# A change to a kernel

A Trainium2 kernel in raw Bass. Each change is traced through the code before it is run; then its result is given, and at the end why.

## The inputs

From the reference program:

~~~python
D_MODEL = 1024
BATCH = 1
SEQ = 1024
DEPTH = 2
CTX_LEN = 256
GRID_W = 64
SWA_HEADS = 4
SWA_KV_HEADS = 2
SWA_HEAD_DIM = 64
SWA_WINDOW = 128
SWA_BLOCK = 128
DN_HEADS = 4
DN_HEAD_DIM = 64
DN_CONV = 5
DN_CHUNK = 64
RET_HEADS = 4
RET_QK_DIM = 32
RET_V_DIM = 64
RET_CHUNK = 64
MLA_HEADS = 4
MLA_Q_RANK = 256
MLA_KV_RANK = 128
MLA_NOPE_DIM = 64
MLA_ROPE_DIM = 32
MLA_V_DIM = 64
MLA_BLOCK = 128
D_FF = 4 * D_MODEL
ROPE_BASE = 10000.0
NORM_EPS = 1e-6
LN_EPS = 1e-5
DEEPNORM_ALPHA = (2 * DEPTH) ** 0.25
DEEPNORM_BETA = (8 * DEPTH) ** -0.25
SWA_Q = SWA_HEADS * SWA_HEAD_DIM
SWA_KV = SWA_KV_HEADS * SWA_HEAD_DIM
DN_W = DN_HEADS * DN_HEAD_DIM
RET_QK = RET_HEADS * RET_QK_DIM
RET_V = RET_HEADS * RET_V_DIM
MLA_OUT = MLA_HEADS * MLA_V_DIM
MIX_WIDTH = SWA_Q + DN_W + RET_V + MLA_OUT
IN_SPLITS = (SWA_Q, SWA_KV, SWA_KV, 3 * DN_W, DN_W, 4 * DN_HEADS, RET_QK, RET_QK, RET_V, RET_V,
             MLA_Q_RANK, MLA_KV_RANK, MLA_ROPE_DIM)
IN_WIDTH = sum(IN_SPLITS)
~~~

The reference program's inputs, by name, type and shape:

~~~text
x: float32 [1, 1024, 1024]
c: float32 [1, 1024]
ctx: float32 [1, 256, 1024]
c_ctx: float32 [1024]
ada_w: float32 [2, 1024, 6144]
ada_b: float32 [2, 6144]
w_in: float32 [2, 1024, 2736]
swa_sink: float32 [2, 4]
dn_conv_w: float32 [2, 5, 768]
dn_a_log: float32 [2, 2, 4]
dn_dt_bias: float32 [2, 2, 4]
dn_norm_g: float32 [2, 64]
ret_log1m_gamma: float32 [2, 2, 4]
ret_norm_g: float32 [2, 256]
mla_q_norm: float32 [2, 256]
mla_w_uq: float32 [2, 256, 384]
mla_kv_norm: float32 [2, 128]
mla_w_ukv: float32 [2, 128, 512]
w_out: float32 [2, 1024, 1024]
ln1_g: float32 [2, 1024]
ln1_b: float32 [2, 1024]
w_ff1: float32 [2, 1024, 4096]
w_ff2: float32 [2, 4096, 1024]
ln2_g: float32 [2, 1024]
ln2_b: float32 [2, 1024]
~~~

## The kernel

This version passes the check below. Parts that the changes do not touch are left out, as marked.

~~~python
from contextlib import ExitStack, contextmanager
import numpy as np
import concourse.bass as bass
from concourse import mybir
ALU = mybir.AluOpType
ACT = mybir.ActivationFunctionType
AX = mybir.AxisListType
F32 = mybir.dt.float32
F32R = mybir.dt.float32r
P = 128
DM = 1024
KT = DM // P
NCTX, NLAT = 256, 1024
NTOK = NCTX + NLAT
NT = NTOK // P
# ... lines 16 to 18 left out
H = 4
CW = 512
FG = 8
FW = 4 * DM // FG
# ... lines 23 to 27 left out
LEVELS = 5
# ... lines 29 to 42 left out
def chunk_params():
    at, out = 0, {}
# ... lines 45 to 51 left out
def rope_tables():
# ... lines 53 to 55 left out
    row, col = (pos // GRID_W).astype(f), (pos % GRID_W).astype(f)
    angs = []
    for dim in (64, None, 32):
        if dim is None:
            angs.append(pos.astype(f)[:, None] * freqs(32))
        else:
            inv = freqs(dim // 2)
# ... lines 63 to 89 left out
    for lv in range(LEVELS):
        same = (c >> (lv + 1)) == (s >> (lv + 1))
# ... lines 92 to 111 left out
        self.e, self.name, self.sems, self.book = eng, name, sems, book
        self.seen, self.at = {}, {}
        self.i, self.times, self.loops, self.n, self.base, self.phase = None, 1, 0, 0, 0, 0
    def nth(self, name, k=1, per=0):
        v = self.seen.get(name, 0) + k
        return v + self.i * per if per and self.i is not None else v
    def passed(self, name, n):
        self.seen[name] = self.seen.get(name, 0) + n
    def tally(self, name, n=1):
        key = (self.phase, name)
        self.book["new"][key] = self.book["new"].get(key, 0) + n * self.times
        return n
# ... lines 124 to 147 left out
        for name, per in signals:
# ... lines 149 to 175 left out
def build(nc, d, book):
    with ExitStack() as ctx:
        sb = lambda name, shape: ctx.enter_context(nc.sbuf_tensor(name, shape, F32))
        ps = ctx.enter_context(nc.psum_tensor("ps", [P, 8, 512], F32))
        sems = {n: ctx.enter_context(nc.semaphore(n)) for n in SEM_NAMES}
# ... lines 181 to 183 left out
        cst, at = {}, 0
        for n_, w_ in cshape.items():
            cst[n_] = consts[:, at:at + w_]
            at += w_
        ident, ones = cst["ident"], cst["ones"]
        two = lambda n_: cst[n_].rearrange("p (a b) -> p a b", a=2)
# ... lines 190 to 199 left out
        with ExitStack() as once:
            Xn, Hn, Yn, ring, temp = (once.enter_context(nc.sbuf_tensor(n, s_, F32)) for n, s_ in shapes.items())
        Xn_r, Hn_r, Yn_r, ring_r, temp_r = (ctx.enter_context(nc.sbuf_tensor(n + "_parts", s_, F32R)) for n, s_ in shapes.items())
# ... lines 203 to 207 left out
        def cut(region, base, *shape):
            n = int(np.prod(shape))
            ap = region[:, base:base + n]
            if len(shape) == 2:
                ap = ap.rearrange("p (a b) -> p a b", a=shape[0])
            if len(shape) == 3:
                ap = ap.rearrange("p (a b c) -> p a b c", a=shape[0], b=shape[1])
            return ap, base + n
# ... lines 216 to 256 left out
        for _ in range(3):
# ... lines 258 to 278 left out
        r_kzs, g2 = cut(Yn, g1, 2, NTOK)
        assert g2 <= 6 * NTOK
        r_decay, h0 = cut(temp, 0, 2, H, P)
        r_qs, _ = cut(temp, 0, 2, 2, P)
# ... lines 283 to 289 left out
        PADDED = NTOK + 8
# ... lines 291 to 306 left out
        cv_y, _ = cut(Yn, 2 * NTOK, PADDED - 4)
        ringf = ring[:].rearrange("p a b -> p (a b)")
        n_sq, l1 = cut(ringf, 0, 4, NTOK)
        n_sel = ringf[:, l1:l1 + 641]
        n_gather, l2 = cut(ringf, l1, 4, 32)
        n_widen, l2 = cut(ringf, l2, 4, P)
        n_eps, l3 = cut(ringf, l2, 1)
        n_root, l4 = cut(ringf, l3, 320)
        assert l4 <= 2 * KT * CW
        sc, y0, r0_ = [], 2 * NTOK, 0
# ... lines 317 to 324 stand in the diff
                half_, r0_ = cut(ringf, r0_, LEVELS, P)
                b["atm"].append(half_)
            for n_ in ("at", "qkd"):
                b[n_] = []
                for _ in range(2):
                    half_, r0_ = cut(ringf, r0_, H, P)
                    b[n_].append(half_)
                if q_ == 0:
                    third, spare = cut(Hn, spare, H, P)
                    b[n_].append(third)
            for n_ in ("kt", "vn", "r"):
                b[n_], y0 = cut(Yn, y0, 256)
            b["o"], y0 = cut(Yn, y0, H, 64)
            b["ex"], spare = cut(Hn, spare, H, P)
            b["S"], spare = cut(Hn, spare, 2, P)
            b["kept"], spare = cut(Hn, spare, 256)
            sc.append(b)
        assert y0 <= 4 * NTOK and r0_ <= 8192 and gap <= j1 + PADDED - 4 and spare <= KT * NTOK
        H_hi, _ = cut(temp_r, 0, KT, NTOK)
        H_lo, _ = cut(Hn_r, 0, KT, NTOK)
        G_hi, _ = cut(Xn_r, 0, KT, NTOK)
        Y_lo, _ = cut(Yn_r, 0, KT, NTOK)
# ... lines 347 to 353 left out
        ln_r, _ = cut(temp, 2048, 3, 512)
        squares, _ = cut(temp, 0, KT, NTOK)
# ... lines 356 to 393 left out
        def swa_plan(L):
# ... lines 395 to 404 left out
            plan = [(what, n_, 0) for n_ in range(3) for what in ("scores", "soft")]
# ... lines 406 to 439 left out
        def latent_ada(L):
            at_ = {}
            for c in range(len(ADA_WITH[L])):
                for step, what in enumerate((("rows", 2 * c), ("rows", 2 * c + 1), ("cond", c))):
                    at_[5 * c + 2 + step if c else (-2, -1, 1)[step]] = what
# ... lines 445 to 462 left out
        def scan_plan():
            both = lambda what, s_, lv=0: [(what, s_, 0, lv), (what, s_, 1, lv)]
            one = lambda what, s_, q, lv=0: [(what, s_, q, lv)] if 0 <= s_ < NT else []
            part = lambda what, s_, q, heads=range(H): [i_ for h in heads for i_ in one(what, s_, q, h)]
            plan = []
            for q in range(2):
                plan += one("gsum", 0, q)
            for q in range(2):
# ... lines 471 to 494 stand in the diff
                plan += both(what, NT - 1)
            return plan
        blocks32 = [slice(32 * n_, 32 * n_ + 32) for n_ in range(4)]
        blocks64 = [slice(0, 64), slice(64, P)]
        def pair_of(q, c):
            return (2 * c, 2 * c + 1) if q == 0 else (2 * c + 1, 2 * c)
        def kept_back(q):
# ... lines 502 to 537 left out
        def _(sp):
# ... lines 539 to 558 left out
            for L in range(DEPTH):
# ... lines 560 to 572 left out
                if L:
                    for c, (lo, hi) in enumerate(SEGMENTS[1:]):
                        for b in range(2):
                            ks = slice(4 * b, 4 * b + 4)
                            sp.wait_ge(sems["ln_out"], 2 * (c + 1) + b + 1)
                            sp.dma_start(d["kept"][:, ks, lo - NCTX:hi - NCTX], X[:, ks, lo:hi]).then_inc(sems[f"x_part_{2 * c + b}"], 16)
# ... lines 579 to 583 left out
                else:
                    for n_ in range(4):
                        sp.wait_ge(sems[f"x_part_{n_}"], x_saved(n_))
                    sp.dma_start(X[:, :, NCTX:NTOK], d["kept"]).then_inc(sems["x_back"], 16)
# ... lines 588 to 610 left out
        def _(pe):
# ... lines 612 to 626 left out
            def channel_product(bank, w, j, x, lo, hi, between={}):
# ... lines 628 to 633 left out
                m.then_inc(sems["prod"], tally("prod"))
            def first_product(w, lo, hi):
# ... lines 636 to 645 left out
                m.then_inc(sems["prod"], tally("prod"))
# ... lines 647 to 663 left out
            def ada_turn(bank):
                pe.wait_ge(sems["ada_kept"], state["rows"])
                for s_ in range(2):
                    kept = chunk_at(state["chunk"] - 2 + s_)[:, 0:512]
# ... lines 668 to 723 left out
            def latent_attention(L):
# ... lines 725 to 727 left out
                def scores(n_, part):
                    t, h = units[n_]
                    base, main, tail = latent_scores(n_, t)
# ... lines 731 to 760 left out
                def weigh(n_):
# ... lines 762 to 764 left out
                    for c in range(first[n_], first[n_ + 1]):
                        _, k0, k1 = chunks[c]
                        pe.wait_ge(sems["pT_act"], nth("pT_act", c + 1))
                        for k in range(k0, k1):
                            half_ = slice(64 * (k % 2), 64 * (k % 2) + 64)
# ... lines 770 to 794 left out
            def swa_attention(L):
                units, chunks, first, plan = swa_plan(L)
                group = [slice(0, 64), slice(64, 128)]
                flat = [ps[:, 2 * g:2 * g + 2, :].rearrange("p a b -> p (a b)") for g in range(2)]
# ... lines 799 to 944 left out
            def dn_norm():
# ... lines 946 to 965 left out
                for x_, j in enumerate(NORM_ORDER):
# ... lines 967 to 970 left out
                    for s_, (lo, hi) in enumerate(norm_segments):
                        m = pe.matmul(ps[32 * s_:32 * s_ + 32, 0, 0:320], n_gather[:, j, :], n_sq[:, j, lo:hi], start=(x_ == 0), stop=(x_ == 3),
                                      skip_group_check=True)
# ... lines 974 to 987 left out
                for q in range(2):
                    m = pe.matmul(ps[:, 5, (2 + q) * P:(3 + q) * P], lg, tri[:, q, :], start=True, stop=True, skip_group_check=True)
                m.then_inc(sems["dn_gate_mm"], tally("dn_gate_mm"))
                turns(2, 6, range(2, NT // 2))
            def dn_scan():
                of = lambda h: slice(h * 64, (h + 1) * 64)
                of32 = lambda h, at_=0: slice(at_ + h * 32, at_ + (h + 1) * 32)
                for what, s_, q, lv in scan_plan():
                    b, tile, back = sc[q], scan_tiles[s_][q], kept_back(q)
                    at_, qkd, atm, inv = b["at"][s_ % back], b["qkd"][s_ % back], b["atm"][s_ % 2], b["inv"]
                    cols = slice(tile * P, (tile + 1) * P)
                    pair, prod, tail = ps[:, q, :], ps[:, 2 + q, :], ps[:, 4 + q, :]
                    have, off = blocks64[q], blocks64[1 - q]
                    if what == "gsum":
# ... lines 1002 to 1005 left out
                        for e in range(2):
                            for g, bank in enumerate(scan_banks(s_, q)):
                                rows, at_row = blocks64[g], 32 * (2 * g + e) + gate_col(q, tile)
                                m = pe.matmul(ps[:, bank, e * P:(e + 1) * P], ident[rows, at_row:at_row + 1].broadcast_to([64, P]), g_row[rows, q, :],
                                              start=True, stop=True, skip_group_check=True)
                        m.then_inc(sems[f"u_g{q}"], tally(f"u_g{q}"))
                    if what == "gram":
# ... lines 1013 to 1017 left out
                        m.then_inc(sems[f"u_gram{q}"], tally(f"u_gram{q}"))
                    if what == "pk":
                        pe.wait_ge(sems[f"u_kq{q}"], nth(f"u_kq{q}", 2 * s_ + 2))
                        for r in blocks32:
                            m = pe.matmul(ps[r, scan_banks(s_, q)[0], 0:P], ident[r, r], at_[r, :, r], start=True, stop=True, skip_group_check=True)
                        m.then_inc(sems[f"u_pk{q}"], tally(f"u_pk{q}"))
                    if what == "seed":
                        pe.wait_ge(sems[f"u_start{q}"], nth(f"u_start{q}", s_ + 1))
# ... lines 1026 to 1047 stand in the diff
                            for r in blocks32:
                                upper = atm[r, 0, of32(h)] if lv == 1 else b["upper"][r, h, :]
                                m = pe.matmul(pair[r, of32(h)], upper, b["step"][r, h, :], start=False, stop=(lv == 4), skip_group_check=True)
                        m.then_inc(sems[f"u_umm{q}"], tally(f"u_umm{q}"))
                    if what == "a":
                        for q_ in range(2):
                            pe.wait_ge(sems[f"u_lower{q_}"], nth(f"u_lower{q_}", 4 * s_ + 4))
                            for h in range(H):
# ... lines 1056 to 1062 stand in the diff
                        for q_ in range(2):
                            pe.wait_ge(sems[f"u_upper{q_}"], nth(f"u_upper{q_}", 4 * s_ + 4))
# ... lines 1065 to 1071 stand in the diff
                        if s_:
                            pe.wait_ge(sems[f"u_tv{q}"], nth(f"u_tv{q}", 4 * s_))
                        else:
                            pe.wait_ge(sems["u_packed1"], nth("u_packed1", 1))
                        for a_ in (1, 0):
                            for j in range(2):
                                m = pe.matmul(tail[:, 256 * a_ + j * P:256 * a_ + (j + 1) * P], raw[:, 2 * a_ + j, cols], b["S"][:, j, :],
                                              start=True, stop=True, skip_group_check=True)
                        m.then_inc(sems[f"u_tmm{q}"], tally(f"u_tmm{q}"))
                    if what == "x1":
                        pe.wait_ge(sems[f"u_r{q}"], nth(f"u_r{q}", s_ + 1))
                        pe.wait_ge(sems[f"u_inv{q}"], nth(f"u_inv{q}", (2 - q) * (s_ + 1)))
                        for h in range(H):
                            m = pe.matmul(tail[have, of(h)], inv[have, h, :], b["r"][have, of(h)], start=True, stop=True, skip_group_check=True)
                        m.then_inc(sems[f"u_tmm{q}"], tally(f"u_tmm{q}"))
                    if what == "off":
                        pe.wait_ge(sems[f"u_x1{q}"], nth(f"u_x1{q}", s_ + 1))
                        for h in range(H):
                            m = pe.matmul(tail[off, 256 + h * 64:320 + h * 64], at_[have, h, off], b["vn"][have, of(h)], start=True, stop=True, skip_group_check=True)
                        m.then_inc(sems[f"u_tmm{q}"], tally(f"u_tmm{q}"))
                    if what == "x2":
                        pe.wait_ge(sems[f"u_tv{q}"], nth(f"u_tv{q}", 4 * s_ + 2))
                        for h in range(H):
                            m = pe.matmul(tail[off, of(h)], inv[off, h, :], b["r"][off, of(h)], start=True, stop=True, skip_group_check=True)
                        m.then_inc(sems[f"u_tmm{q}"], tally(f"u_tmm{q}"))
                    if what == "tail":
                        pe.wait_ge(sems[f"u_tv{q}"], nth(f"u_tv{q}", 4 * s_ + 3))
                        pe.wait_ge(sems[f"u_kt{q}"], nth(f"u_kt{q}", s_ + 1))
                        for h in range(H):
                            pe.matmul(tail[blocks64[h % 2], (h // 2) * 64:(h // 2 + 1) * 64], b["kt"][:, of(h)], b["vn"][:, of(h)],
                                      start=True, stop=True, skip_group_check=True)
                        pe.wait_ge(sems[f"u_mask{q}"], nth(f"u_mask{q}", s_ + 1))
                        for h in range(H):
                            m = pe.matmul(tail[:, 256 + h * 64:320 + h * 64], qkd[:, h, :], b["vn"][:, of(h)],
                                          start=True, stop=True, skip_group_check=True)
# ... lines 1107 to 1131 left out
            def project_out(L):
# ... lines 1133 to 1137 left out
                for c in range(1, len(cols) if L == 0 else 0):
                    wide = cols[c - 1][1] - cols[c - 1][0] == 512
# ... lines 1140 to 1155 left out
            def mlp(L):
# ... lines 1157 to 1169 left out
                def down_half(s, per, ready):
# ... lines 1171 to 1173 left out
                    for j in range(4):
                        for c, (lo, hi) in enumerate(cols):
# ... lines 1176 to 1179 left out
                            product(4 + n_ % 4, w, j, (U_hi, U_lo), FW // P, lo, hi).then_inc(sems["prod"], tally("prod"))
# ... lines 1181 to 1183 left out
                for n_, (c, s, j) in enumerate(order):
# ... lines 1185 to 1190 left out
                    product(n_ % 4, up_weights(s), j, (H_hi, H_lo), KT, *cols[c], hooks.get(n_, {})).then_inc(sems["prod"], tally("prod"))
# ... lines 1192 to 1198 left out
                with ln.loop(FG - 2, [("relu", up), ("hidden", up), ("evac_dve", down), ("split", 4)]):
                    n_ = 0
                    for s in range(2):
                        pe.wait_ge(sems["split"], nth("split", s + 1, 4))
                        for j in range(2):
                            for lo, hi in cols:
                                if n_ >= 4:
                                    pe.wait_ge(sems["relu"], nth("relu", n_ - 3, up))
                                product(n_ % 4, up_weights(s), j, (H_hi, H_lo), KT, lo, hi).then_inc(sems["prod"], tally("prod"))
# ... lines 1208 to 1212 left out
                for s in range(2):
                    pe.wait_ge(sems["split"], nth("split", s + 1))
                    for j in range(2):
                        for lo, hi in cols:
                            if n_ >= 4:
                                pe.wait_ge(sems["relu"], nth("relu", n_ - 3))
                            product(n_ % 4, up_weights(s), j, (H_hi, H_lo), KT, lo, hi).then_inc(sems["prod"], tally("prod"))
# ... lines 1220 to 1229 left out
                for n_, (j, lo, hi) in enumerate(down_order(L)):
# ... lines 1231 to 1238 left out
                    product(4 + n_ % 4, w, j % 4, (U_hi, U_lo), FW // P, lo, hi, hooks.get((j, lo, hi), {})).then_inc(sems["prod"], tally("prod"))
# ... lines 1240 to 1285 left out
        def _(act):
# ... lines 1287 to 1290 left out
            kept = {"n": 0}
            def flat(ap):
                return ap.rearrange("p a b -> p (a b)")
            def silu_conditions():
                A(flat(cc_tanh), flat(cc), ACT.Tanh, scale=0.5).then_inc(sems["silu_c"], 1)
            def ada_keep(bank):
                c, j = kept["n"] // 2, kept["n"] % 2
                act.wait_ge(sems["ada_rows"], kept["n"] + 1)
                A(chunk_at(ADA_AT[c] + j)[:, 0:512], ps[:, bank, :], ACT.Copy).then_inc(sems["ada_kept"], 1)
                kept["n"] += 1
            n_high = {"n": 0}
            def split_high():
                n_ = HALF_AT[n_high["n"]]
                n_high["n"] += 1
                raw_, hi_, _ = half_views(n_)
                act.wait_ge(*chunk_signal(n_))
                A(hi_, raw_, ACT.Copy).then_inc(sems["w_high"], 1)
            def split_high_part(b):
                n_ = HALF_AT[n_high["n"]]
                n_high["n"] += b
                raw_, hi_, _ = half_views(n_)
# ... lines 1312 to 1342 left out
            def mla_item(i):
# ... lines 1344 to 1360 left out
                if NT <= x < 2 * NT:
# ... lines 1362 to 1365 left out
                    A(m_v[:, x - NT, :].rearrange("p (h c) -> p h c", h=H), up[:, :, 64:128], ACT.Copy).then_inc(sems["up_v"], tally("up_v"))
# ... lines 1367 to 1371 left out
            def swa_attention(L):
                units, chunks, first, plan = swa_plan(L)
                for what, n_, ci in plan:
                    t, j = units[n_]
                    n_k = len(swa_keys(t)[0])
                    if what == "soft":
                        pair = swa_pair(n_)
# ... lines 1379 to 1393 left out
            def latent_attention(L):
# ... lines 1395 to 1407 left out
                def turned(c):
                    _, k0, k1 = chunks[c]
# ... lines 1410 to 1464 left out
            def retention():
                for i in range(3 * NT + 3):
# ... lines 1467 to 1472 left out
                    if NT <= u < 2 * NT:
                        A(r_v[:, u % NT, :], ps[:, u % 2, 0:256], ACT.Copy).then_inc(sems["z_sb"], tally("z_sb"))
# ... lines 1475 to 1480 left out
                    if 0 <= v < NT:
                        act.wait_ge(sems["qkT_mm"], nth("qkT_mm", v + 1))
                        A(r_qkT[:, 0, tile_cols(v)], ps[:, 2, 0:P], ACT.Copy, scale=float(32 ** -0.5))
                        A(r_qkT[:, 1, tile_cols(v)], ps[:, 2, P:2 * P], ACT.Copy).then_inc(sems["qkT_sb"], tally("qkT_sb"))
# ... lines 1485 to 1496 left out
            def dn_project():
# ... lines 1498 to 1502 left out
                for j in range(6):
                    for n_ in range(3 * j, 3 * j + 3):
                        if n_ % 2 == 0:
                            lo, hi = SEGMENTS[n_ % 3]
                            act.wait_ge(sems["prod"], nth("prod", n_ + 1 - 2))
                            if n_ in (6, 12):
                                act.sem_inc(sems["half_free"], 1)
                            off = 2 if lo < NCTX else 6
                            A(raw[:, j, lo + off:hi + off], ps[:, n_ % 4, 0:hi - lo], ACT.Copy).then_inc(sems["evac_act"], tally("evac_act"))
# ... lines 1512 to 1516 left out
                for t in range(NT):
# ... lines 1518 to 1520 left out
                    A(d_z[:, t, :], ps[:, 4 + t % 2, 0:256], ACT.Copy).then_inc(sems["z_sb"], tally("z_sb"))
                ln.passed("c_y", 6)
                ln.passed("z_mm", NT)
            def dn_norm():
                ab = d_ab.rearrange("p t (q a h) -> p t q a h", q=2, a=2)
                def turned(c):
# ... lines 1527 to 1532 left out
                    A(out, ps[:, bank, :].rearrange("p (t c) -> p t c", t=2), ACT.Copy, scale=scale).then_inc(sems["qkT_sb"], tally("qkT_sb"))
# ... lines 1534 to 1548 left out
                A(flat(d_w), flat(d_w), ACT.Ln).then_inc(sems["dn_gates2"], tally("dn_gates2"))
# ... lines 1550 to 1552 left out
                A(flat(g_row), ps[:, 5, 2 * P:4 * P], ACT.Copy)
# ... lines 1554 to 1556 left out
            def dn_scan():
                hd32 = lambda ap: ap.rearrange("p (h c) -> p h c", h=H)
                for what, s_, q, lv in scan_plan():
                    b, tile = sc[q], scan_tiles[s_][q]
                    have = blocks64[q]
                    if what == "arg":
                        if lv == 0:
# ... lines 1564 to 1567 left out
                        m = A(b["ex"][:, lv, :], ps[:, scan_banks(s_, q)[lv // 2], (lv % 2) * P:(lv % 2 + 1) * P], ACT.Relu,
                              bias=g_tok[:, lv, at_col:at_col + 1], scale=-1.0)
                        if lv == H - 1:
                            m.then_inc(sems[f"u_decay{q}"], tally(f"u_decay{q}"))
                    if what == "exp":
                        act.wait_ge(sems[f"u_decay{q}"], nth(f"u_decay{q}", 2 * s_ + 1))
                        A(flat(b["ex"]), flat(b["ex"]), ACT.Exp, scale=-1.0).then_inc(sems[f"u_decay{q}"], tally(f"u_decay{q}"))
                    if what == "pk":
                        act.wait_ge(sems[f"u_pk{q}"], nth(f"u_pk{q}", s_ + 1))
                        if s_:
                            act.wait_ge(sems[f"u_staged{q}"], nth(f"u_staged{q}", 2 * s_))
                        A(flat(b["pk"]), ps[:, scan_banks(s_, q)[0], 0:P], ACT.Copy).then_inc(sems[f"u_packed{q}"], tally(f"u_packed{q}"))
                    if what == "y":
                        act.wait_ge(sems[f"u_ymm{q}"], nth(f"u_ymm{q}", 4 * s_ + lv))
# ... lines 1582 to 1588 stand in the diff
                    if what == "b":
                        act.wait_ge(sems["u_lmm0"], nth("u_lmm0", 2 * s_ + 2))
                        for q_ in range(2):
                            act.wait_ge(sems[f"u_wide{q_}"], nth(f"u_wide{q_}", s_ + 1))
# ... lines 1593 to 1599 stand in the diff
                        A(b["vn"][have], ps[have, 4 + q, 0:256], ACT.Copy, scale=-1.0).then_inc(sems[f"u_x1{q}"], tally(f"u_x1{q}"))
            def gate(g_, L):
                lo, hi = tokens(L)[0]
                sq = flat(g_["sq"])
                for c in range(2):
                    n_ = NT * 128
                    A(sq[:, c * n_:(c + 1) * n_], g_["o"][:, c * n_:(c + 1) * n_], ACT.Square).then_inc(sems["sq_done"], tally("sq_done"))
                A(flat(g_["th"]), flat(g_["z"]), ACT.Tanh, scale=0.5).then_inc(sems["g_tanh"], tally("g_tanh"))
# ... lines 1608 to 1611 left out
                for c in range(NT // 2):
                    if c == 3:
# ... lines 1614 to 1616 left out
                        for k in (4, 0):
                            A(H_hi[:, k:k + 4, lo:hi], Y[:, k:k + 4, lo:hi], ACT.Copy).then_inc(sems["h_high"], tally("h_high"))
                    act.wait_ge(sems["yT_mm"], nth("yT_mm", c + 1))
                    A(Y[:, g_["rows"]:g_["rows"] + 2, 2 * c * P:2 * (c + 1) * P], ps[:, 5 + c % 2, :].rearrange("p (a b) -> p a b", a=2), ACT.Copy,
                      scale=g_["gain"]).then_inc(sems["yT_sb"], tally("yT_sb"))
            def project_out(L):
# ... lines 1623 to 1625 left out
                for c, (lo, hi) in enumerate(cols):
                    for k in (0, 4):
                        if c:
                            A(H_hi[:, k:k + 4, lo:hi], Y[:, k:k + 4, lo:hi], ACT.Copy).then_inc(sems["h_high"], tally("h_high"))
                for i in range(2 if L == 0 else 1):
                    act.wait_ge(sems["prod"], nth("prod", 2 * len(cols) * (i + 1)))
# ... lines 1632 to 1636 left out
                ln.passed("prod", 8 * len(cols))
# ... lines 1638 to 1645 left out
            def settle_and_mlp(L):
# ... lines 1647 to 1653 left out
                def modulated(c):
# ... lines 1655 to 1663 left out
                    A(H_hi[:, 0:4, lo:hi], Hm[:, 0:4, lo:hi], ACT.Copy).then_inc(sems["h_high"], tally("h_high"))
                    act.wait_ge(sems["ln_moved"], nth("ln_moved", c + 1))
                    A(H_hi[:, 4:8, lo:hi], Hm[:, 4:8, lo:hi], ACT.Copy).then_inc(sems["h_high"], tally("h_high"))
                def squared(n_, j, lo, hi, per, frees):
                    act.wait_ge(sems["prod"], nth("prod", n_ + 1, per and all_))
# ... lines 1669 to 1689 left out
                A(half_hi[0], half[0], ACT.Copy).then_inc(sems["split"], tally("split"))
# ... lines 1691 to 1783 left out
        def _(dve):
# ... lines 1785 to 1789 left out
            def flat(ap):
                return ap.rearrange("p a b -> p (a b)")
# ... lines 1792 to 1893 left out
            def swa_attention(L):
                units, chunks, first, plan = swa_plan(L)
                flat_ = [ps[:, 2 * g:2 * g + 2, :].rearrange("p a b -> p (a b)") for g in range(2)]
                for what, n_, ci in plan:
                    t, j = units[n_]
                    keys, side = swa_keys(t)
                    n_k, pair = len(keys), swa_pair(n_)
# ... lines 1901 to 2047 left out
            def dn_project():
# ... lines 2049 to 2057 left out
                for j in range(6):
                    for n_ in range(3 * j, 3 * j + 3):
                        if n_ % 2:
                            lo, hi = SEGMENTS[n_ % 3]
                            dve.wait_ge(sems["prod"], nth("prod", n_ + 1 - 2))
                            off = 2 if lo < NCTX else 6
                            TS(raw[:, j, lo + off:hi + off], ps[:, n_ % 4, 0:hi - lo], 1.0, None, ALU.mult).then_inc(sems["evac_dve"], tally("evac_dve"))
# ... lines 2065 to 2079 left out
            def dn_norm():
# ... lines 2081 to 2093 left out
                TS(flat(d_w), flat(d_w), 1.0, None, ALU.add).then_inc(sems["dn_gates"], tally("dn_gates"))
# ... lines 2095 to 2097 left out
                for x_, j in enumerate(NORM_ORDER):
# ... lines 2099 to 2102 left out
                    if x_ == 1:
                        dve.wait_ge(sems["dn_gates2"], nth("dn_gates2", 2))
                        link(TT(flat(d_x), flat(d_x), flat(d_w), ALU.add))
# ... lines 2106 to 2113 left out
                TS(g_exp[:, 0, :], flat(g_tok), 1.0, None, ALU.mult)
                TT(g_exp[:, 1, :], ps[:, 5, P:2 * P], flat(g_tok), ALU.subtract).then_inc(sems["dn_gate_sb"], tally("dn_gate_sb"))
            def dn_scan():
# ... lines 2117 to 2119 left out
                for what, s_, q, lv in scan_plan():
                    b, tile, back = sc[q], scan_tiles[s_][q], kept_back(q)
                    at_, qkd = b["at"][s_ % back], b["qkd"][s_ % back]
                    eg, tail = gate_exp(0, q, tile), ps[:, 4 + q, :]
                    gram = grams[(scan_banks(s_, q)[0] - 4) // 2]
                    off = blocks64[1 - q]
                    if what == "at":
                        if lv == 0:
# ... lines 2128 to 2131 left out
                        m = STT(at_[:, lv, :], gram[:, lv % 2, 1, lv // 2, :], d_bt[:, tile, 4 * q + lv:4 * q + lv + 1], b["ex"][:, lv, :],
                                ALU.mult, ALU.mult)
                        if lv == H - 1:
                            m.then_inc(sems[f"u_kq{q}"], tally(f"u_kq{q}"))
                    if what == "qkd":
                        if s_ >= back:
                            dve.wait_ge(sems[f"u_tmm{q}"], nth(f"u_tmm{q}", 5 * (s_ - back) + 5))
# ... lines 2139 to 2150 stand in the diff
                            dve.wait_ge(sems[f"u_tmm{q}"], nth(f"u_tmm{q}", 5 * s_ - 1))
                        TT(b["inv"].rearrange("p h (n c) -> p h n c", n=2), spread(b["upper"], 2, 2), spread(in_pair, 1, H), ALU.mult)\
                            .then_inc(sems[f"u_wide{q}"], tally(f"u_wide{q}"))
                    if what == "reach":
                        dve.wait_ge(sems[f"u_tmm{q}"], nth(f"u_tmm{q}", 5 * s_ + 1))
                        if s_:
                            dve.wait_ge(sems[f"u_acc{q}"], nth(f"u_acc{q}", s_))
                        TT(hd(b["r"]), hd(tail[:, 256:512]), spread(eg, 2, 64), ALU.mult)
                        TT(b["o"], hd(tail[:, 0:256]), spread(eg, 2, 64), ALU.mult).then_inc(sems[f"u_tv{q}"], tally(f"u_tv{q}"))
                    if what == "off":
                        dve.wait_ge(sems[f"u_tmm{q}"], nth(f"u_tmm{q}", 5 * s_ + 3))
                        TT(b["r"][off], tail[off, 256:512], b["r"][off], ALU.add).then_inc(sems[f"u_tv{q}"], tally(f"u_tv{q}"))
                    if what == "x2":
                        dve.wait_ge(sems[f"u_tmm{q}"], nth(f"u_tmm{q}", 5 * s_ + 4))
                        TT(hd(b["vn"]), hd(tail[:, 0:256]), spread(d_bt[:, tile, 4 * q:4 * q + 4], 2, 64), ALU.mult).then_inc(sems[f"u_tv{q}"], tally(f"u_tv{q}"))
                    if what == "tail":
                        dve.wait_ge(sems[f"u_tmm{q}"], nth(f"u_tmm{q}", 5 * s_ + 5))
                        dve.wait_ge(sems[f"u_kept{q}"], nth(f"u_kept{q}", s_ + 1))
                        for e in range(2):
                            rows = slice(64 * e, 64 * e + 64)
                            TT(b["S"][rows, :, rows], b["kept"].rearrange("p (j c) -> p j c", j=2)[rows, :, rows], tail[rows, 0:P].rearrange("p (j c) -> p j c", j=2), ALU.add)
                        TT(flat(b["o"]), tail[:, 256:512], flat(b["o"]), ALU.add).then_inc(sems[f"u_tv{q}"], tally(f"u_tv{q}"))
            def gate(g_):
                heads, th = (lambda ap, n: ap.rearrange("p (h c) -> p h c", h=n)), flat(g_["th"])
# ... lines 2175 to 2181 left out
                STT(th, th, 1.0, flat(g_["z"]), ALU.add, ALU.mult)
                dve.wait_ge(sems["g_rstd"], nth("g_rstd", 1))
                link(dve.reciprocal(g_["rs"], g_["root"]))
                for c in range(NT // 2):
                    o_ = g_["o_pair"](c)
                    o2 = heads(flat(d_o[:, 2 * c:2 * c + 2, :]), 2 * H)
# ... lines 2188 to 2249 left out
            def project_out(L):
# ... lines 2251 to 2262 left out
                for n_, (i, c, j) in enumerate(out_order(L)):
                    lo, hi = cols[c]
                    wide = c and cols[c - 1][1] - cols[c - 1][0] == 512
# ... lines 2266 to 2273 left out
                    dve.wait_ge(sems["prod"], nth("prod", n_ + 1))
# ... lines 2275 to 2284 left out
            def settle_and_mlp(L):
# ... lines 2286 to 2306 left out
                for n_ in range(down):
                    dve.wait_ge(sems["prod"], nth("prod", up + n_ + 1))
# ... lines 2309 to 2315 left out
                with ln.loop(FG - 2, [("sq_done", up), ("prod", up + down)]):
                    for n_ in range(up):
                        hide(n_, n_ // len(cols), *cols[n_ % len(cols)], 1)
                    for n_ in range(down):
                        dve.wait_ge(sems["prod"], nth("prod", up + n_ + 1, up + down))
# ... lines 2321 to 2326 left out
            def layer_end(L, up, down):
# ... lines 2328 to 2336 left out
                for n_, (j, lo, hi) in enumerate(order):
# ... lines 2338 to 2346 left out
                    dve.wait_ge(sems["prod"], nth("prod", up + n_ + 1))
# ... lines 2348 to 2408 left out
        def _(pool):
# ... lines 2410 to 2472 left out
            def swa_attention(L):
                units, chunks, first, plan = swa_plan(L)
                for what, n_, ci in plan:
# ... lines 2476 to 2481 left out
            def dn_stage():
                pool.wait_ge(sems["qkT_mm"], nth("qkT_mm", NT // 2))
                pool.memset(d_o[:], 0.0)
                for q in range(2):
                    pool.memset(sc[q]["S"], 0.0)
            def dn_scan():
                hd = lambda ap: ap.rearrange("p (h c) -> p h c", h=H)
                for what, s_, q, lv in scan_plan():
                    b, tile, back = sc[q], scan_tiles[s_][q], kept_back(q)
                    qkd, atm = b["qkd"][s_ % back], b["atm"][s_ % 2]
                    if what == "mask":
                        pool.wait_ge(sems[f"u_kq{q}"], nth(f"u_kq{q}", 2 * s_ + 2))
                        TT(qkd, qkd, spread(tri[:, q, :], 1, H), ALU.mult).then_inc(sems[f"u_mask{q}"], tally(f"u_mask{q}"))
                    if what == "atm":
                        pool.wait_ge(sems[f"u_packed{q}"], nth(f"u_packed{q}", s_ + 1))
                        if s_ >= 2:
                            pool.wait_ge(sems[f"u_ymm{q}"], nth(f"u_ymm{q}", 4 * s_ - 4))
                        link(TT(hd(atm[:, 0, :]), b["pk"], spread(levels[:, q, 0, :], 1, H), ALU.mult))
# ... lines 2500 to 2506 stand in the diff
                        if s_:
                            pool.wait_ge(sems[f"u_tv{q}"], nth(f"u_tv{q}", 4 * s_))
                        TT(hd(b["kept"]), hd(b["S"].rearrange("p a b -> p (a b)")), spread(gate_exp(2, q, tile), 2, 64), ALU.mult)\
                            .then_inc(sems[f"u_kept{q}"], tally(f"u_kept{q}"))
                    if what == "kt":
                        if s_:
                            pool.wait_ge(sems[f"u_tmm{q}"], nth(f"u_tmm{q}", 5 * s_))
                        TT(hd(b["kt"]), hd(kv_tok[:, tile, 0:256]), spread(gate_exp(1, q, tile), 2, 64), ALU.mult).then_inc(sems[f"u_kt{q}"], tally(f"u_kt{q}"))
                    if what == "acc":
# ... lines 2516 to 2567 left out
def pack_chunk(w, rows, cols):
    part = w[rows:rows + DM][:, cols]
# ... lines 2570 to 2593 left out
def pack_mlp(w):
    out = []
    for L in range(DEPTH):
        for g in range(FG):
# ... lines 2598 to 2600 left out
            for c in range(2):
                part = w["w_ff2"][L][g * FW:(g + 1) * FW, c * DM // 2:(c + 1) * DM // 2]
# ... lines 2603 to 2621 left out
def kernel(**inputs):
# ... lines 2623 to 2642 left out
    def program(book):
        nc = _bacc.Bacc("TRN2", target_bir_lowering=False, num_devices=1)
        d = {k: nc.dram_tensor("in_" + k, v.shape, F32, kind="ExternalInput").ap() for k, v in arrays.items()}
        d["kept"] = nc.dram_tensor("kept_x", (P, KT, NLAT), F32, kind="Internal").ap()
# ... lines 2647 to 2656 left out
~~~

## The check

Each version is built for the chip and then run in the instruction-level simulator with its race detector on. The run must end, and the outputs must be finite and agree with the reference within bounds. A version can fail by a data race, a semaphore race, a deadlock, NaN or inf, wrong values, a read of memory that it has not written, or a refusal by the build. The simulator fills memory that was never written with NaN and refuses most reads of bytes that still belong to an earlier tile.

## Change 1, to the kernel above

~~~diff
--- before.py
+++ after.py
@@ -317,8 +317,12 @@
         spare = j8
         for q_ in range(2):
             b = {}
-            for n_ in ("lower", "upper", "step", "pk"):
+            for n_ in ("upper", "step", "pk"):
                 b[n_], r0_ = cut(ringf, r0_, H, 32)
+            b["lower"] = []
+            for _ in range(2):
+                half_, y0 = cut(Yn, y0, H, 32)
+                b["lower"].append(half_)
             b["inv"], r0_ = cut(ringf, r0_, H, 64)
             b["atm"] = []
             for _ in range(2):
@@ -471,24 +475,23 @@
                 plan += part("arg", 0, q) + one("exp", 0, q) + one("gram", 0, q)
             for q in range(2):
                 plan += part("at", 0, q) + one("qkd", 0, q) + one("mask", 0, q) + one("pk", 0, q) + one("atm", 0, q)
-            plan += one("gsum", 1, 0) + part("arg", 1, 0) + one("exp", 1, 0)
-            plan += both("start", 0) + both("seed", 0) + one("gram", 1, 0) + part("at", 1, 0) + both("kept", 0) + both("kt", 0)
+            plan += one("gsum", 1, 0) + part("arg", 1, 0)
+            plan += both("start", 0) + both("seed", 0) + both("kept", 0) + both("kt", 0)
             for s_ in range(NT):
                 y, u = (lambda lv, w_=w_: both(w_, s_, lv) for w_ in "yu")
                 late = lambda what, q, s_=s_: one(what, s_ - 1, q)
                 soon = lambda what, q, s_=s_: one(what, s_ + 1, q)
                 then = lambda what, q, s_=s_: one(what, s_ + 2, q)
-                plan += y(1) + late("x1", 0) + late("x1", 1) + soon("qkd", 0) + soon("mask", 0)
-                plan += u(1) + late("off", 0) + late("off", 1) + soon("pk", 0)
-                plan += y(2) + late("x2", 0) + soon("gsum", 1) + late("x2", 1) + soon("atm", 0)
-                plan += u(2) + part("arg", s_ + 1, 1) + late("tail", 0) + soon("exp", 1)
-                plan += y(3) + soon("gram", 1) + late("tail", 1)
-                plan += u(3) + part("at", s_ + 1, 1)
-                plan += y(4) + soon("qkd", 1) + late("acc", 0) + late("acc", 1) + one("reach", s_, 0)
-                plan += u(4) + soon("pk", 1) + one("reach", s_, 1) + soon("atm", 1)
-                plan += [("a", s_, 0, 0)] + both("wide", s_) + soon("start", 0) + then("gsum", 0)
-                plan += [("b", s_, 0, 0)] + soon("seed", 0) + soon("start", 1) + soon("mask", 1) + soon("seed", 1)
-                plan += part("arg", s_ + 2, 0) + then("exp", 0) + then("gram", 0) + part("at", s_ + 2, 0)
+                plan += y(1) + soon("exp", 0) + soon("gram", 0)
+                plan += u(1) + late("x1", 0) + late("x1", 1) + part("at", s_ + 1, 0)
+                plan += y(2) + late("off", 0) + late("off", 1) + soon("qkd", 0) + soon("mask", 0)
+                plan += u(2) + soon("pk", 0) + late("x2", 0) + soon("gsum", 1) + late("x2", 1) + soon("atm", 0)
+                plan += part("arg", s_ + 1, 1, (0, 1)) + y(3) + part("arg", s_ + 1, 1, (2, 3)) + late("tail", 0)
+                plan += u(3) + soon("exp", 1) + soon("gram", 1) + late("tail", 1) + late("acc", 0) + late("acc", 1)
+                plan += y(4) + part("at", s_ + 1, 1) + one("reach", s_, 0) + soon("start", 0)
+                plan += u(4) + soon("qkd", 1) + soon("pk", 1) + soon("atm", 1) + one("rest", s_, 0) + one("reach", s_, 1) + one("rest", s_, 1)
+                plan += [("a", s_, 0, 0)] + then("gsum", 0) + soon("seed", 0) + soon("start", 1) + both("wide", s_) + part("arg", s_ + 2, 0)
+                plan += soon("seed", 1) + [("b", s_, 0, 0)] + soon("mask", 1)
                 if s_:
                     plan += both("kept", s_) + both("kt", s_)
             for what in ("x1", "off", "x2", "tail", "acc"):
@@ -1026,22 +1029,22 @@
                         if s_:
                             pe.wait_ge(sems[f"u_lower{q}"], nth(f"u_lower{q}", 4 * s_))
                         for r in blocks32:
-                            m = pe.matmul(pair[r, 0:P], ident[r, r], b["lower"][r].rearrange("p h c -> p (h c)"), start=True, stop=False, skip_group_check=True)
+                            m = pe.matmul(pair[r, 0:P], ident[r, r], b["lower"][s_ % 2][r].rearrange("p h c -> p (h c)"), start=True, stop=False, skip_group_check=True)
                         m.then_inc(sems[f"u_umm{q}"], tally(f"u_umm{q}"))
                     if what == "y":
                         if lv == 1:
                             pe.wait_ge(sems[f"u_staged{q}"], nth(f"u_staged{q}", 2 * s_ + 2))
-                            if s_ and q == 1:
-                                pe.wait_ge(sems["u_inv0"], nth("u_inv0", 2 * s_))
-                                pe.wait_ge(sems["u_inv1"], nth("u_inv1", s_))
                         else:
                             pe.wait_ge(sems[f"u_lower{q}"], nth(f"u_lower{q}", 4 * s_ + lv - 1))
                         for h in range(H):
                             for r in blocks32:
-                                m = pe.matmul(prod[r, of32(h)], atm[r, lv, of32(h)], b["lower"][r, h, :], start=True, stop=True, skip_group_check=True)
+                                m = pe.matmul(prod[r, of32(h)], atm[r, lv, of32(h)], b["lower"][s_ % 2][r, h, :], start=True, stop=True, skip_group_check=True)
                         m.then_inc(sems[f"u_ymm{q}"], tally(f"u_ymm{q}"))
                     if what == "u":
                         pe.wait_ge(sems[f"u_ysb{q}"], nth(f"u_ysb{q}", 4 * s_ + lv))
+                        if lv == 1 and q == 1 and s_:
+                            pe.wait_ge(sems["u_inv0"], nth("u_inv0", 2 * s_))
+                            pe.wait_ge(sems["u_inv1"], nth("u_inv1", s_))
                         if lv > 1:
                             pe.wait_ge(sems[f"u_upper{q}"], nth(f"u_upper{q}", 4 * s_ + lv - 1))
                         for h in range(H):
@@ -1056,7 +1059,7 @@
                                 for c in range(2):
                                     near, far = (blocks32[n_] for n_ in pair_of(q_, c))
                                     m = pe.matmul(ps[far, 2, of32(h, P)], sc[q_]["at"][s_ % kept_back(q_)][near, h, far],
-                                                  sc[q_]["lower"][near, h, :], start=True, stop=True, skip_group_check=True)
+                                                  sc[q_]["lower"][s_ % 2][near, h, :], start=True, stop=True, skip_group_check=True)
                         m.then_inc(sems["u_lmm0"], tally("u_lmm0"))
                     if what == "b":
                         pe.wait_ge(sems["u_inv0"], nth("u_inv0", 2 * s_ + 1))
@@ -1065,7 +1068,7 @@
                             for h in range(H):
                                 for c in range(2):
                                     near, far = (blocks32[n_] for n_ in pair_of(q_, c))
-                                    m = pe.matmul(ps[near, 3, of32(h, P)], sc[0]["step"][far, h, :], sc[q_]["upper"][far, h, :],
+                                    m = pe.matmul(ps[near, 1, of32(h, P)], sc[0]["step"][far, h, :], sc[q_]["upper"][far, h, :],
                                                   start=True, stop=True, skip_group_check=True)
                         m.then_inc(sems["u_lmm0"], tally("u_lmm0"))
                     if what == "reach":
@@ -1582,7 +1585,7 @@
                         A(flat(b["step"]), ps[:, 2 + q, 0:P], ACT.Copy).then_inc(sems[f"u_ysb{q}"], tally(f"u_ysb{q}"))
                     if what == "u":
                         act.wait_ge(sems[f"u_umm{q}"], nth(f"u_umm{q}", 5 * s_ + lv + 1))
-                        A(flat(b["lower"]), ps[:, q, 0:P], ACT.Copy).then_inc(sems[f"u_lower{q}"], tally(f"u_lower{q}"))
+                        A(flat(b["lower"][s_ % 2]), ps[:, q, 0:P], ACT.Copy).then_inc(sems[f"u_lower{q}"], tally(f"u_lower{q}"))
                     if what == "a":
                         act.wait_ge(sems["u_lmm0"], nth("u_lmm0", 2 * s_ + 1))
                         A(flat(sc[0]["step"]), ps[:, 2, P:2 * P], ACT.Copy, scale=-1.0).then_inc(sems["u_inv0"], tally("u_inv0"))
@@ -1593,7 +1596,7 @@
                             for c in range(2):
                                 n_, f_ = pair_of(q_, c)
                                 near, far = blocks32[n_], blocks32[f_ % 2]
-                                m = A(sc[q_]["inv"][near, :, far], hd32(ps[near, 3, P:2 * P]), ACT.Copy)
+                                m = A(sc[q_]["inv"][near, :, far], hd32(ps[near, 1, P:2 * P]), ACT.Copy)
                             m.then_inc(sems[f"u_inv{q_}"], tally(f"u_inv{q_}"))
                     if what == "x1":
                         act.wait_ge(sems[f"u_tmm{q}"], nth(f"u_tmm{q}", 5 * s_ + 2))
@@ -2139,12 +2142,12 @@
                         TT(by_half(qkd), gram[:, :, 0, :, :], by_half(b["ex"]), ALU.mult).then_inc(sems[f"u_kq{q}"], tally(f"u_kq{q}"))
                     if what == "start":
                         dve.wait_ge(sems[f"u_staged{q}"], nth(f"u_staged{q}", 2 * s_ + 1))
-                        if s_:
-                            dve.wait_ge(sems["u_lmm0"], nth("u_lmm0", 2 * s_ - 1))
-                        dve.transpose(flat(b["lower"]), b["atm"][s_ % 2][:, 0, :]).then_inc(sems[f"u_start{q}"], tally(f"u_start{q}"))
+                        if s_ >= 2:
+                            dve.wait_ge(sems["u_lmm0"], nth("u_lmm0", 2 * s_ - 3))
+                        dve.transpose(flat(b["lower"][s_ % 2]), b["atm"][s_ % 2][:, 0, :]).then_inc(sems[f"u_start{q}"], tally(f"u_start{q}"))
                     if what == "u":
                         dve.wait_ge(sems[f"u_lower{q}"], nth(f"u_lower{q}", 4 * s_ + lv))
-                        dve.transpose(flat(b["upper"]), flat(b["lower"])).then_inc(sems[f"u_upper{q}"], tally(f"u_upper{q}"))
+                        dve.transpose(flat(b["upper"]), flat(b["lower"][s_ % 2])).then_inc(sems[f"u_upper{q}"], tally(f"u_upper{q}"))
                     if what == "wide":
                         dve.wait_ge(sems[f"u_upper{q}"], nth(f"u_upper{q}", 4 * s_ + 4))
                         if s_:
@@ -2500,7 +2503,7 @@
                         TT(hd(atm[:, 0, :]), hd(atm[:, 0, :]), spread(levels[:, q, LEVELS, :], 1, H), ALU.add).then_inc(sems[f"u_staged{q}"], tally(f"u_staged{q}"))
                         TT(atm[:, 1:LEVELS, :].rearrange("p l (h c) -> p l h c", h=H), spread(b["pk"], 1, LEVELS - 1), spread(levels[:, q, 1:LEVELS, :], 2, H), ALU.mult)\
                             .then_inc(sems[f"u_staged{q}"], tally(f"u_staged{q}"))
-                    if what == "reach":
+                    if what == "rest":
                         pool.wait_ge(sems[f"u_tv{q}"], nth(f"u_tv{q}", 4 * s_ + 1))
                         TT(b["r"], kv_tok[:, tile, 256:512], b["r"], ALU.subtract).then_inc(sems[f"u_r{q}"], tally(f"u_r{q}"))
                     if what == "kept":
~~~

### Trace

1. Hunks in order.
- Buffers: `lower` leaves `ringf` and becomes two [4,32] halves per q in `Yn`; every later ring and Yn offset of the scan shifts.
- Plan: `exp`/`gram`/`at` of (s+1,0) move inside iteration s, `start`/`seed` move before `b`, and `arg` of q 1 is split into (0,1) and (2,3). A new item `rest` appears.
- PE `seed`, `y`, `a`: index `lower[s_ % 2]`. The `u_inv0`/`u_inv1` waits go from `y` to `u`, lv 1, q 1.
- PE and ACT `b`: bank 3 becomes bank 1, columns P:2P.
- ACT `u`, DVE `start`, DVE `u`: halves of `lower`. The `start` wait becomes `2 * s_ - 3` for s_ >= 2.
- Pool: `reach` becomes `rest`.

2. Space. Per q, Yn takes 2·128 (`lower`) + 3·256 + 256 = 1280 columns. From 2560, two q end at 5120, and `y0 <= 4 * NTOK` is 5120 <= 5120. The ring per q is 3·128 + 256 + 1280 + 1024 + 1024 = 3968, so 7936 <= 8192. Both asserts hold. q 0's third `at`/`qkd` parts stay in Hn.

3. Do the shifted buffers land on live data? `cv_y` covers Yn 2560..3844. It is convolution output, while `lower` is first written by `start` in the scan, after the norm phase. Ring `at` of q 1 is now 5888..6912, over the end of `n_root` (5761..6081). Its write needs the gram of (0,1), a PE matmul issued after the norm's matmuls, and matmuls complete in program order. Other users of Yn 4608..5120 are in omitted lines; nothing printed conflicts.

4. Double-buffered `lower`: is the weaker wait enough? `start(s+1)` writes half (s+1)%2, last used by s-1, and waits `u_lmm0 >= 2s-1`, which is `a(s-1)`. That matmul group follows every PE `y` and `seed` of s-1, and it waited `u_lower{q_}` at 4(s-1)+4 for both q, so the ACT writes are done too. The DVE transposes of that half are covered by the DVE's own wait in `wide(s-1)`, on `u_upper` at 4(s-1)+4. For s_ = 0 and 1 the halves are fresh. Closed by `2 * s_ - 3`.

5. ACT `u` lv writes `lower[s%2]` while DVE `u` lv-1 may still read it? ACT waits `u_umm` at 5s+lv+1, and PE `u` lv waited `u_upper` at 4s+lv-1. Ordered. The `upper` rewrite of the next step comes after PE `u(1)` of s+1, which is behind `b(s)` on PE. `step` of q 0 is rewritten after PE `y(1)` of s+1, also behind `b(s)`.

6. Plan order, middle trip s = 3. PE runs y1, gram(4,0), u1, x1(2), y2, off(2), u2, pk(4,0), x2(2,0), gsum(4,1), x2(2,1), y3, tail(2,0), u3, gram(4,1), tail(2,1), y4, reach(3,0), u4, pk(4,1), reach(3,1), a(3), gsum(5,0), seed(4,0), seed(4,1), b(3). `u_tmm` stays reach, x1, off, x2, tail: 16 is reach(3), 15 is tail(2). DVE `reach(3)` waits 16 and `u_acc` 3; pool `acc(2)` is ahead of `rest(3)` in the plan, so both are met.

7. Could seed(4,1) before b(3) deadlock? It waits `u_start1` 5. DVE `start(4,1)` needs `u_staged1` 9, from pool atm(4,1). That needs ACT pk(4,1), which needs PE pk(4,1), which needs DVE qkd(4,1). All are earlier in each queue than the items that wait. `rest(3,q)` needs DVE reach(3,q), whose PE part is ahead. On the DVE, `wide(3)` comes after `start(4,1)` and needs only upper 16 and tmm 14. No cycle. Waits inside `gsum`, `gram` and `arg` lv 0 are in omitted lines; their relative order over banks is kept.

8. Trips at the ends. s = 0: no `x1(-1)` through `one`; exp(1,0) follows arg(1,0) of the prologue. s = 9: items for s 10 and 11 vanish by `0 <= s_ < NT`, and the closing `both(what, NT - 1)` stays. `part("arg", s_ + 1, 1, (0, 1))` fits the signature of `part`.

9. `rest`: pool waits `u_tv` at 4s+1, as before under the other name, and increments `u_r{q}`; PE `x1` waits s+1. The subtraction is only renamed and placed later.

10. Bank 1 access across engines. `b(s)` on PE writes bank 1. ACT `u(4)` of q 1 read bank 1, and `a(s)` waited `u_lower1` 4s+4, so that read is over. ACT `b` reads bank 1 after `u_lmm0` 2s+2; the next PE write there is `u(1)` of (s+1,1), and the moved wait `u_inv0` 2(s+1), `u_inv1` s+1 holds it. `y` in banks 2 and 3 no longer meets ACT's `b` read, and ACT's `a` read of bank 2 is held by PE `b`'s `u_inv0` wait at 2s+1. No bank conflict.

11. The same bank also holds an open accumulation. `seed` does `pe.matmul(pair[r, 0:P], ... start=True, stop=False)`, with pair = bank 1 for q = 1. `u` then adds with `start=False`. Does anything with `start=True` touch bank 1 between them? The plan reads `soon("seed", 1) + [("b", s_, 0, 0)]`, then the next iteration's `y(1)`, gram, `u(1)`. So on PE: seed(s+1,1), b(s), y(1), u(1).

12. `b` writes `ps[near, 1, of32(h, P)]` with `start=True`. near is blocks 0 and 2 for q_ 0 (pair_of gives (0,1), (2,3)) and blocks 1 and 3 for q_ 1 ((1,0), (3,2)). All four quadrants of bank 1 are hit. The Trainium skill's PSUM page states that a first-flagged matmul clears the written bits over the whole 2 KiB bank on each quadrant it writes, not just its own columns, while the data stays; a later matmul without the flag overwrites where the bit is clear. Disjoint columns 128..255 against 0..127 therefore do not protect the seed.

13. Follow it for s = 0. seed(1,1) puts level 0 plus identity in bank 1, columns 0:128, bits set. b(0) sets bits on columns 128..255 and clears those of 0..127. u(1) of (1,1) writes `pair[r, of32(h)]` with `start=False` onto clear bits: it overwrites, and the seed is gone. lv 2..4 add onto that. So `lower` for q = 1 lacks the seed in every step s = 1..9. Previously `b` used bank 3, which carries no open group, and nothing else opened in banks 0 or 1.

14. Consequence: ACT copies the wrong sum to `lower`, then DVE to `upper`, `wide` and `b` to `inv`, and `x1`/`x2` multiply by an inverse that has lost its unit diagonal. The values are sums and products of finite data, with no division; the outputs of one direction of the scan are plainly wrong. `skip_group_check=True` leaves no group check to complain about it.

15. Ranking: one fault, certain on every schedule because it lies in PE program order. Races on `lower`, bank 1 and the moved waits close; no printed line shows a cycle or missing space. The forecast is a run that ends with finite but wrong outputs, since b(s) clears the written bits of the seed that u(1) is meant to add to.

Verdict before the run: it gives wrong values (chance of passing: 5 in 100).

### Result

The version failed with a data race.

~~~text
PsumBankConflict: PSUM bank conflict (core 0): PE WRITE(ps) and the earlier PE WRITE(ps) both use PSUM bank 1, partitions 0-31, and nothing orders them: the earlier instruction is PE instruction #4531 and engine PE is only synchronized with PE instructions through #4522. PSUM collision: two Tensor Engine matmuls from different row tiles (stationary operands at SBUF partitions 0 and 32, tiling mode 32x32) write the same PSUM bank quadrant (partitions 0-31 and 0-31) without ordering. The PE array runs different row tiles of one tiling mode concurrently; on trn2 this is NRT error 1004 (PSUM_COLLISION) at 4 or more fp32 columns per matmul and silently wrong sums at 1-2 columns.
Prior Instruction I-5972 :  PE Matmult wait:S[u_lower1]>=4 out=[dt.float32@ps_set+512:[[4096, 32], [1, 128]]] in=[dt.float32@Yn_set+3968:[[10240, 32], [1, 128]], dt.float32@consts_set:[[2820, 32], [1, 32]]] start_tensor_calc=True stop_tensor_calc=False tile_size=(32, 32) tile_position=(0, 0) 
Current Instruction I-5978 :  PE Matmult wait:S[u_upper0]>=4 out=[dt.float32@ps_set+640:[[4096, 32], [1, 32]]] in=[dt.float32@ring_set+262144:[[8192, 32], [1, 32]], dt.float32@ring_set+262272:[[8192, 32], [1, 32]]] start_tensor_calc=True stop_tensor_calc=True tile_size=(32, 32) tile_position=(32, 0) 
~~~

## Trying a fix

Steps 11 and 12 found the pair; step 10 wrongly closed bank 1. I-5972 is `seed` (1,1), row tile 0, columns 512..639; I-5978 is `b` (0), row tile 32, column 640, both on partitions 0-31. Bank 3 holds no open group, but needs its wait back in `y`.

~~~diff
--- before.py
+++ after.py
@@ -1035,4 +1035,7 @@
                         if lv == 1:
                             pe.wait_ge(sems[f"u_staged{q}"], nth(f"u_staged{q}", 2 * s_ + 2))
+                            if s_ and q == 1:
+                                pe.wait_ge(sems["u_inv0"], nth("u_inv0", 2 * s_))
+                                pe.wait_ge(sems["u_inv1"], nth("u_inv1", s_))
                         else:
                             pe.wait_ge(sems[f"u_lower{q}"], nth(f"u_lower{q}", 4 * s_ + lv - 1))
@@ -1043,7 +1046,4 @@
                     if what == "u":
                         pe.wait_ge(sems[f"u_ysb{q}"], nth(f"u_ysb{q}", 4 * s_ + lv))
-                        if lv == 1 and q == 1 and s_:
-                            pe.wait_ge(sems["u_inv0"], nth("u_inv0", 2 * s_))
-                            pe.wait_ge(sems["u_inv1"], nth("u_inv1", s_))
                         if lv > 1:
                             pe.wait_ge(sems[f"u_upper{q}"], nth(f"u_upper{q}", 4 * s_ + lv - 1))
@@ -1069,5 +1069,5 @@
                                 for c in range(2):
                                     near, far = (blocks32[n_] for n_ in pair_of(q_, c))
-                                    m = pe.matmul(ps[near, 1, of32(h, P)], sc[0]["step"][far, h, :], sc[q_]["upper"][far, h, :],
+                                    m = pe.matmul(ps[near, 3, of32(h, P)], sc[0]["step"][far, h, :], sc[q_]["upper"][far, h, :],
                                                   start=True, stop=True, skip_group_check=True)
                         m.then_inc(sems["u_lmm0"], tally("u_lmm0"))
@@ -1597,5 +1597,5 @@
                                 n_, f_ = pair_of(q_, c)
                                 near, far = blocks32[n_], blocks32[f_ % 2]
-                                m = A(sc[q_]["inv"][near, :, far], hd32(ps[near, 1, P:2 * P]), ACT.Copy)
+                                m = A(sc[q_]["inv"][near, :, far], hd32(ps[near, 3, P:2 * P]), ACT.Copy)
                             m.then_inc(sems[f"u_inv{q_}"], tally(f"u_inv{q_}"))
                     if what == "x1":
~~~

`b` leaves the bank of the open seed, so neither the row tiles nor the written bits meet there. In bank 3 the earlier `y` (4) is finished before `a`, and `y` (1) of q 1 waits for both ACT copies of `b`, which stand earlier in the plan, so no cycle forms. The double `lower` and the early seeds stay. The remaining risk is a fault in the reordered `gsum`, `gram` or `arg`, whose waits are partly left out. Chance of passing: 82 in 100.

The patched version passed the check.

The run confirms that `b` in bank 3, with the `u_inv` waits back in `y`, passes; the patched version was not run on a chip. The patch cures the fault: the row tiles no longer meet unordered and no open group is touched. It gives up the move to bank 1, so `y` lv 1 of q 1 waits again for the ACT copies of `b`. Double `lower` and the early seeds stay. No hunk was tested alone.

## Why change 1 failed

The rule is stated by the message and by the Trainium skill's PSUM page: two TensorE writes from different row tiles of one tiling mode may not meet in one PSUM bank × quadrant unordered. With `pair_of(0, 0)` = (0, 1), far is 32:64 and near is 0:32, so `b` sends row tile 32 into quadrant 0. Its waits, `u_inv0` and `u_upper0`, say nothing of the seed of q 1.

Before, `b` used bank 3. Its last PE writer, `y` lv 4 of q 1, was complete because `a` waits `u_lower1` 4s+4.

A chip would be harmed: 32 fp32 columns are beyond the 4 at which page and message give error 1004.

The trace in hindsight. Step 10 went wrong: "No bank conflict." It tested PE against ACT only and never PE against PE. Step 11 put seed(s+1,1) directly before b(s) in bank 1, and step 12 worked out near and far, but only near was used, for the quadrant. The far block is the stationary operand's row tile, and it differs from the seed's. Step 15 then repeated that races on bank 1 close, counted one fault only, and forecast a run that ends with finite but wrong outputs; the check stopped on the collision instead. Comparing `ident[r, r]` with `sc[0]["step"][far, h, :]`, and looking for a wait on `u_umm1`, would have shown the collision.

Steps 12 and 13 name a second fault that the code and the skill page support: `b` with `start=True` clears the open seed's written bits. Step 13 errs in a detail: each head's matmul in `b` has `start=True` and clears the bits of the heads before it in that quadrant, so only the last head's columns, 224 to 255, keep set bits, not 128 to 255. The loss of the seed's bits stands. Its wrong values were never seen in a run, since the check stopped at the first `b` matmul. The patched version lacks this fault too: in bank 3 `b` finds no open group, because `y` there has `start=True, stop=True`.

To carry over. When small-tile matmuls move to another PSUM bank, list each PE neighbour's row tile and output quadrant there. Different row tiles of one tiling mode in one quadrant need a semaphore wait on completion or an explicit drain between them, and an open group there also forbids a new `start=True`.
